# A change to a kernel

A Trainium2 kernel in Tile. Each change is traced through the code before it is run; then its result is given, and at the end why.

## The inputs

From the reference program:

~~~python
D_MODEL = 1024
BATCH = 1
SEQ = 512
DEPTH = 1
D_FF = 2816
D_PLE = 256
D_GMLP = D_MODEL
N_SGU_GROUPS = 4
CHUNK = 128
D_POOL = D_MODEL
POOL_WINDOWS = (2, 4, 8, 16)
N_POOL_GROUPS = len(POOL_WINDOWS)
D_IN = 2 * D_GMLP + D_POOL + 2 * D_MODEL
EPS = 1e-6
PLE_DIM = 256
D_MIX = D_MODEL
HEAD_DIM = 64
RMS_EPS = 1e-6
CONV_W = D_MIX // 4
CONV_K = 3
NSA_HEADS = 6
NSA_KV_HEADS = 2
NSA_GROUP = NSA_HEADS // NSA_KV_HEADS
NSA_W = NSA_HEADS * HEAD_DIM
NSA_KV_W = NSA_KV_HEADS * HEAD_DIM
CMP_BLOCK = 32
CMP_STRIDE = 16
SLC_BLOCK = 64
SLC_TOPK = 16
WIN = 512
Q_BLOCK = 128
FORCE_SCORE = 1e4
DIL_PAIRS = ((128, 1), (512, 4), (2048, 16))
DIL_HEADS_PER_PAIR = 2
DIL_HEADS = DIL_HEADS_PER_PAIR * len(DIL_PAIRS)
DIL_W = DIL_HEADS * HEAD_DIM
DIL_BLOCK = 128
IN_SIZES = ((CONV_W,) * 4
            + (NSA_W,) + (NSA_KV_W,) * 6
            + (NSA_HEADS * 3, NSA_W)
            + (DIL_W,) * 4)
D_IN_2 = sum(IN_SIZES)
_drawn_inputs = setup_inputs
def setup_inputs(seed=0):
    out = dict(first_inputs(seed))
    for name, value in second_inputs(seed + 1).items():
        if name != "x":
            out[name + "_2"] = value
    return out
def setup_inputs(seed=0):
    import zlib
    import numpy as np
    out = dict(_drawn_inputs(seed))
    spreads = {}
    factors = {'ffn1_pre_g': 4.346,
     'ffn1_post_g': 6.114,
     'mix_pre_g': 3.965,
     'sgu_norm_g': 23.774,
     'sgu_b': 8.0,
     'pool_scale': 6.094,
     'mix_post_g': 4.649,
     'ffn2_pre_g': 7.28,
     'ffn2_post_g': 8.0,
     'ple_pre_g': 8.0,
     'ple_post_g': 5.193,
     'norm_mix_2': 3.697,
     'conv_b_2': 34.098,
     'cmp_pe_2': 3.257,
     'p_2': 4.297,
     'w_ple_gate_2': 6.116,
     'w_ple_proj_2': 4.275}
    for name, (base, spread) in spreads.items():
        noise = np.random.default_rng([zlib.crc32(name.encode()), seed]).standard_normal(out[name].shape)
        drawn = base * np.exp(spread * noise) if base else spread * noise
        out[name] = __import__('jax').numpy.asarray(drawn.astype(out[name].dtype))
    for name, factor in factors.items():
        out[name] = (out[name] * factor).astype(out[name].dtype)
    return out
~~~

## The kernel

This version passes the check below. Parts that the changes do not touch are left out, as marked.

~~~python
import contextlib
from contextlib import ExitStack
import concourse.bass as bass
import concourse.tile as tile
from concourse import mybir
from concourse.masks import make_identity
from concourse._compat import with_exitstack
F32 = mybir.dt.float32
F32R = mybir.dt.float32r
I32 = mybir.dt.int32
AF = mybir.ActivationFunctionType
OP = mybir.AluOpType
AX = mybir.AxisListType
P = 128
T = 512
D = 1024
DK = D // P
FF = 2816
FK = FF // P
EPS = 1e-6
NEG = -1e30
HALVES = ((0, 256), (256, 512))
ALL = ((0, 512),)
G_FFN1_PRE, G_FFN1_POST, G_MIX_PRE, G_SGU, G_POOL, G_MIX_POST = 0, 8, 16, 24, 32, 40
G_FFN2_PRE, G_FFN2_POST, G_PLE_PRE, G_PLE_POST, G_MIX2 = 48, 56, 64, 72, 80
G_CONVW, G_CONVB = 88, 94
C_AB, C_AC, C_AH, C_AZ = 0, 256, 512, 768
C_NQ, C_KC, C_VC, C_KS, C_VS, C_KW, C_VW, C_G = 1024, 1408, 1536, 1664, 1792, 1920, 2048, 2176
C_NZ, C_DQ, C_DK, C_DV, C_DZ = 2194, 2578, 2962, 3346, 3730
class Weights:
    def __init__(self, nc, pool, ahead, bufs, raw_bufs, act):
        self.nc, self.pool, self.ahead, self.bufs, self.raw_bufs = nc, pool, ahead, bufs, raw_bufs
        self.act = act
        self.plan, self.ready, self.made, self.used = [], {}, 0, 0
        self.raws, self.specs = {}, []
    def add(self, pieces, nk, ncols, units):
        r = len(self.specs)
        self.specs.append((pieces, nk, ncols))
        for u in units or [None]:
            self.plan.append((r, u))
    def block(self, w, r0, nk, c0, ncols, split=128, act=False):
        src = w[r0:r0 + nk * P, c0:c0 + ncols].rearrange("(k p) c -> p k c", p=P)
        self.add([(0, src)], nk, ncols,
                 None if act else [(0, nk, c, c + split) for c in range(0, ncols, split)])
    def _raw(self, r):
        if r not in self.raws and r < len(self.specs):
            pieces, nk, ncols = self.specs[r]
            t = self.pool.tile([P, 2048], F32, tag="raw", name=f"raw{r}", bufs=self.raw_bufs)
            v = t[:, :nk * ncols].rearrange("p (k c) -> p k c", c=ncols)
            for off, src in pieces:
                self.nc.sync.dma_start(v[:, :, off:off + src.shape[2]], src)
            self.raws[r] = v
        return self.raws.get(r)
    def split(self, hi, lo, src):
        self.nc.scalar.activation(hi, src, AF.Copy)
        self.nc.vector.tensor_tensor(lo, src, hi.bitcast(F32), op=OP.subtract)
    def split_act(self, src):
        if not isinstance(src, list):
            per = 512 // src.shape[2]
            src = [src[:, k:k + per, :] for k in range(0, src.shape[1], per)]
        res = []
        for s in src:
            n, w = s.shape[1], s.shape[2]
            hi, lo = (self.act(F32R)[:, :n * w].rearrange("p (k c) -> p k c", c=w) for _ in range(2))
            self.split(hi, lo, s)
            res += [(hi[:, i, :], lo[:, i, :]) for i in range(n)]
        return res
    def load_act(self, n):
        for r in sorted({r for r, u in self.plan[self.made:] if u is None})[:n]:
            pieces, nk, ncols = self.specs[r]
            per = 512 // ncols
            self.raws[r] = []
            for k in range(0, nk, per):
                v = self.act(F32)[:, :per * ncols].rearrange("p (k c) -> p k c", c=ncols)
                for off, src in pieces:
                    self.nc.sync.dma_start(v[:, :, off:off + src.shape[2]], src[:, k:k + per, :])
                self.raws[r].append(v)
    def make_act(self):
        n = next(n for n in range(self.made, len(self.plan))
                 if self.plan[n][1] is None and n not in self.ready)
        self.ready[n] = self.split_act(self.raws[self.plan[n][0]])
    def _make(self):
        n = self.made
        self.made += 1
        if n in self.ready:
            return
        r, u = self.plan[n]
        v = self._raw(r)
        self._raw(r + 1)
        if u is None:
            self.ready[n] = self.split_act(v)
            return
        k0, k1, c0, c1 = u
        nk, w = k1 - k0, c1 - c0
        hi = self.pool.tile([P, 1024], F32R, tag="wh", name=f"wh{n}", bufs=self.bufs)
        lo = self.pool.tile([P, 1024], F32R, tag="wl", name=f"wl{n}", bufs=self.bufs)
        hi = hi[:, :nk * w].rearrange("p (k c) -> p k c", c=w)
        lo = lo[:, :nk * w].rearrange("p (k c) -> p k c", c=w)
        self.split(hi, lo, v[:, k0:k1, c0:c1])
        self.ready[n] = [(hi[:, k, :], lo[:, k, :]) for k in range(nk)]
    def ensure(self, n):
        while self.made < min(self.used + n, len(self.plan)):
            self._make()
    def fill(self, n):
        while (self.made < min(self.used + n, len(self.plan))
               and self.plan[self.made][1] is not None):
            self._make()
    def next(self, fill=True):
        self.ensure(1)
        n = self.used
        self.used += 1
        if fill:
            self.fill(self.ahead)
        return self.ready.pop(n)
@with_exitstack
def kernel_body(ctx: ExitStack, tc: tile.TileContext, a: dict, out: bass.AP):
    nc = tc.nc
    ctx.enter_context(tc.manual_schedule())
    a = {n: (v[0] if len(v.shape) > 1 and v.shape[0] == 1 else v) for n, v in a.items()}
    cp = ctx.enter_context(tc.tile_pool(name="consts", bufs=1))
    ap_ = ctx.enter_context(tc.tile_pool(name="acts", bufs=58))
    tp = ctx.enter_context(tc.tile_pool(name="tmps", bufs=8))
    sp = ctx.enter_context(tc.tile_pool(name="smalls", bufs=12))
    wp = ctx.enter_context(tc.tile_pool(name="weights", bufs=1))
    pp = ctx.enter_context(tc.tile_pool(name="psum", bufs=8, space=bass.MemoryType.PSUM))
    uid = [0]
    def nm(s):
        uid[0] += 1
        return f"{s}_{uid[0]}"
    def act(dt=F32):
        return ap_.tile([P, T], dt, tag="a", name=nm("a"))
    def tmp(dt=F32):
        return tp.tile([P, T], dt, tag="t", name=nm("t"))
    def small(n, dt=F32):
        w = 16 if n <= 16 else 96
        return sp.tile([P, w], dt, tag=f"s{w}", name=nm("s"), bufs=24 if w == 16 else 4)[:, :n]
    def psum():
        return pp.tile([P, 512], F32, tag="ps", name=nm("ps"))
    W = Weights(nc, wp, 3, 4, 2, act)
    def add_ffn(g, u, d, f0):
        for f in range(f0, FF, 256):
            W.block(a[g], 0, 8, f, 256, act=f == 0)
            W.block(a[u], 0, 8, f, 256, act=f == 0)
        for m in range(0, D, 256):
            for k0, nk in ((0, 8), (8, 8), (16, 6)):
                W.block(a[d], k0 * P, nk, m, 256)
    w2in = a["w_in_2"]
    def w2(c0, n, **kw):
        W.block(w2in, 0, 8, c0, n, **kw)
    def cols(w, c0, c1, act=False):
        for c in range(c0, c1, 256):
            W.block(w, 0, 8, c, 256, act=act)
    add_ffn("ffn1_w_gate", "ffn1_w_up", "ffn1_w_down", 256)
    cols(a["w_in"], 3 * D, 3 * D + 512, True)
    for c in range(4):
        src = a["w_in"][:, D + 256 * c:D + 256 * c + 256].rearrange("(k p) c -> p k c", p=P)
# ... lines 157 to 219 left out
    ident = cp.tile([P, P], F32, name="ident")
    make_identity(nc, ident)
    ones = cp.tile([P, 1], F32, name="ones")
    nc.vector.memset(ones, 1.0)
    mhalf = cp.tile([P, 4], F32, name="mhalf")
# ... lines 225 to 233 left out
    pads = [cp.tile([P, 16 + T], F32, name=f"pad{i}") for i in range(3)]
    for p in pads:
        nc.gpsimd.memset(p[:, :16], 0.0)
    G0 = cp.tile([P, 8], F32, name="gains0")
    G = cp.tile([P, 96], F32, name="gains")
    h = [cp.tile([P, T], F32, name=f"h{k}") for k in range(DK)]
    def gcol(g, k):
        return G[:, g + k:g + k + 1]
    def split_gain(src, gc, hi, lo):
        nc.scalar.activation(hi, src, AF.Copy, scale=gc)
        nc.vector.scalar_tensor_tensor(lo, src, gc, hi.bitcast(F32), op0=OP.mult, op1=OP.subtract)
    split = lambda src, hi, lo: W.split(hi, lo, src)
    def pair():
        return act(F32R), act(F32R)
    def power(col):
        nc.gpsimd.tensor_tensor(col, col, mhalf[:, :col.shape[1]], op=OP.pow)
    def col_to_row(col):
        ps = psum()
        for i in range(col.shape[1]):
            nc.tensor.transpose(ps[:, i * P:(i + 1) * P], col[:, i:i + 1].to_broadcast([P, P]), ident)
        return ps[:, :col.shape[1] * P]
    def mm_k(ps, parts, v, first, last, c0=0, t0=0, t1=T):
        (hi, lo), (xh, xl) = parts, v
        for j, (w, m) in enumerate(((hi, xh), (hi, xl), (lo, xh))):
            nc.tensor.matmul(ps[:, :t1 - t0], w[:, c0:c0 + P], m[:, t0:t1],
                             start=first and j == 0, stop=last and j == 2)
    def mm(ps, unit, xs, k0, first, last, c0=0, t0=0, t1=T):
        nk = len(unit)
        for k in range(nk):
            mm_k(ps, unit[k], xs[k0 + k], first and k == 0, last and k == nk - 1, c0, t0, t1)
    def mm_tok(ps, unit, xs, k0, i, first, last):
        nk = len(unit)
        for k in range(nk):
            (hi, lo), (xh, xl) = unit[k], xs[k0 + k]
            for j, (w, v) in enumerate(((hi, xh), (hi, xl), (lo, xh))):
                nc.tensor.matmul(ps[:, :w.shape[1]], v[:, i * P:(i + 1) * P], w,
                                 start=first and k == 0 and j == 0,
                                 stop=last and k == nk - 1 and j == 2)
    def unit_mm(xs):
        ps = S.slot if S.slot is not None else psum()
        S.slot = None
        side, S.side = S.side, []
        u = W.next(S.fill)
        for k in range(DK):
            mm_k(ps, u[k], xs[k], k == 0, k == DK - 1)
            for job in side[len(side) * k // DK:len(side) * (k + 1) // DK]:
                job()
        return ps
    def unit_mm_finish(xs):
        u = W.next(False)
        ps = psum()
        mm(ps, u[:4], xs, 0, True, False)
        S.finish[0]()
        mm(ps, u[4:], xs, 4, False, True)
        S.finish[1]()
        W.fill(W.ahead)
        return ps
    class Norm:
        def __init__(self):
            self.acc = act()
            self.row = act()
            self.seen = set()
            self.late = []
            self.col = [None] * 4
        def add(self, src, hf, eng, late=False):
            t0, t1 = HALVES[hf] if hf is not None else (0, T)
            new = {0, 1} if hf is None else {hf}
            if not new & self.seen:
                self.seen |= new
                nc.scalar.activation(self.acc[:, t0:t1], src, AF.Square)
            else:
                sq, acc = tmp()[:, :t1 - t0], self.acc[:, t0:t1]
                nc.scalar.activation(sq, src, AF.Square)
                self.late.append(lambda: eng.tensor_tensor(acc, acc, sq, op=OP.add))
                if not late:
                    self.flush()
        def flush(self):
            while self.late:
                self.late.pop(0)()
        def column(self, hf):
            ps = psum()
            for i in range(2):
                t = (2 * hf + i) * P
                nc.tensor.matmul(ps[:, i:i + 1], self.acc[:, t:t + P], ones, start=True, stop=True)
            c = small(2)
            nc.vector.tensor_scalar(c, ps[:, :2], 1.0 / D, EPS, op0=OP.mult, op1=OP.add)
            power(c)
            self.c = c
            for i in range(2):
                self.col[2 * hf + i] = c[:, i:i + 1]
        def to_row(self, hf):
            t0, t1 = HALVES[hf]
            nc.scalar.activation(self.row[:, t0:t1], col_to_row(self.c), AF.Copy)
    class State:
        pass
    S = State()
    S.slot, S.fill, S.side = None, True, []
    warm = psum()
    def warm_up(n):
        for _ in range(n):
            nc.tensor.transpose(warm[:, :P], ident, ident)
# ... lines 335 to 338 left out
    xs = [pair() for _ in range(DK)]
    units0 = [[], []]
    S.open = [psum() for _ in range(4)]
    def open_k(k, units, pss, xs, t0=0, t1=T, hf=0):
        for u in range(4):
            mm_k(pss[u][:, t0:t1], units[u // 2][k], xs[k], k == 0, k == DK - 1, (u % 2) * P, t0, t1)
    norm0 = Norm()
    prev = None
    for k in range(DK + 1):
# ... lines 348 to 353 left out
            if o == 0:
                for j in range(2):
                    units0[j] += W.split_act([raw0[j][q]])
        if k == 1:
            warm_up(4)
        if k:
            nc.scalar.activation(h[k - 1], prev, AF.Copy)
            norm0.add(h[k - 1], None, nc.vector)
            if k < DK:
                open_k(k - 1, units0, S.open, xs)
        prev = ps
    W.ensure(3)
    open_k(7, units0, S.open, xs)
    norm0.column(0)
    S.row, S.xs = norm0.row, xs
    pg = psum()
    nc.tensor.transpose(pg[:, :96], grow, ident[:96, :96])
    nc.vector.tensor_copy(G, pg[:, :96])
    for g in (G_FFN1_POST, G_FFN2_POST):
        nc.vector.tensor_scalar(G[:, g:g + 8], G[:, g:g + 8], 0.5, None, op0=OP.mult)
    S.finish = (lambda: (norm0.to_row(0), norm0.column(1)), lambda: norm0.to_row(1))
    def boundary(g_post, g_pre, f, fnorm, tail_mm, tail_evac, w0=0, w1=0):
        W.ensure(1)
        for p in tail_mm[0]:
            p()
        tail_evac(0)
        fnorm.flush()
        nn = Norm()
        xs = [None] * DK
        us = {}
        def chain(hf, step):
            t0, t1 = HALVES[hf]
            k = step
            if k < DK:
                us[k] = tmp()[:, :t1 - t0]
                (nc.gpsimd if k % 2 else nc.vector).tensor_tensor(
                    us[k], f[k][:, t0:t1], fnorm.row[:, t0:t1], op=OP.mult)
            nn.flush()
            k = step - 1
            if 0 <= k < DK:
                hk = h[k][:, t0:t1]
                nc.vector.scalar_tensor_tensor(hk, us.pop(k), gcol(g_post, k), hk, op0=OP.mult,
                                               op1=OP.add)
                nc.scalar.activation(xs[k][0][:, t0:t1], hk, AF.Copy, scale=gcol(g_pre, k))
            k = step - 2
            if 0 <= k < DK:
                hk = h[k][:, t0:t1]
                nc.vector.scalar_tensor_tensor(xs[k][1][:, t0:t1], hk, gcol(g_pre, k),
                                               xs[k][0][:, t0:t1].bitcast(F32), op0=OP.mult,
                                               op1=OP.subtract)
                nn.add(hk, hf, nc.gpsimd, True)
        b = tail_mm[1]
        for p in b[:2 + w0]:
            p()
        fnorm.column(0)
        W.ensure(2)
        b[2 + w0]()
        fnorm.to_row(0)
        for p in b[3 + w0:]:
            p()
        for k in range(DK):
            xs[k] = pair()
        for step in range(5):
            chain(0, step)
        tail_evac(1)
        units = [W.next(False), W.next(False)]
        pss = [psum() for _ in range(4)]
        opens = lambda hf, ks: [open_k(k, units, pss, xs, *HALVES[hf]) for k in ks]
        chain(0, 5)
        fnorm.flush()
        chain(0, 6)
        opens(0, range(3 + w1))
        fnorm.column(1)
        for step in range(7, 10):
            chain(0, step)
        opens(0, (3 + w1,))
        fnorm.to_row(1)
        opens(0, range(4 + w1, 5))
        for step in range(8):
            chain(1, step)
        opens(0, (5, 6, 7))
        opens(1, (0, 1))
        nn.flush()
        nn.column(0)
        for step in range(8, 10):
            chain(1, step)
        nn.flush()
        W.ensure(2)
        opens(1, (2, 3, 4, 5, 6))
        nn.to_row(0)
        opens(1, (7,))
        S.xs, S.row, S.norm, S.open = xs, nn.row, nn, pss
        S.finish = (lambda: nn.column(1), lambda: nn.to_row(1))
    def ffn(g_post, g_pre, extra=None):
        xs, row = S.xs, S.row
        hid = []
        def gate_evac(ps):
            s = tmp()
            nc.vector.tensor_tensor(s, ps, row, op=OP.mult)
            nc.scalar.activation(s, s, AF.Silu)
            nc.gpsimd.tensor_tensor(s, s, row, op=OP.mult)
            return s
        def up_evac(ps, s):
            nc.vector.tensor_tensor(s, ps, s, op=OP.mult)
            hid.append(pair())
            split(s, *hid[-1])
        for fp in range(1, FK // 2):
            sil = []
            for j in range(2):
                ps = unit_mm_finish(xs) if fp == 1 and j == 0 else unit_mm(xs)
                if fp == 1 and j == 0:
                    for i in range(2):
                        sil.append(gate_evac(S.open[i]))
                    for i in range(2):
                        up_evac(S.open[2 + i], sil[i])
                    sil = []
                sil.append(gate_evac(ps))
            for j in range(2):
                up_evac(unit_mm(xs), sil[j])
        if extra is not None:
            S.load()
        f = [act() for _ in range(DK)]
        fnorm = Norm()
        for mp in range(3):
            if mp == 1 and extra is not None:
                extra()
            pss = [psum(), psum()]
            for k0 in (0, 8, 16):
                for j in range(2):
                    mm(pss[j], W.next(), hid, k0, k0 == 0, k0 == 16)
            for j in range(2):
                nc.scalar.activation(f[2 * mp + j], pss[j], AF.Copy)
                for hf, (t0, t1) in enumerate(HALVES):
                    fnorm.add(pss[j][:, t0:t1], hf, nc.gpsimd)
        pss = [[psum(), psum()] for _ in range(2)]
        for j in range(2):
            u = W.next()
            for hf, (t0, t1) in enumerate(HALVES):
                mm(pss[hf][j], u, hid, 0, True, False, t0=t0, t1=t1)
        us = [W.next(False) for _ in range(4)]
        def part(x, hf, k):
            t0, t1 = HALVES[hf]
            mm(pss[hf][x % 2], us[x][k:k + 4], hid, 8 + 8 * (x // 2) + k, False, x > 1 and k == 4,
               t0=t0, t1=t1)
        def tail_evac(hf):
            t0, t1 = HALVES[hf]
            for j in range(2):
                fnorm.add(pss[hf][j][:, :256], hf, nc.vector, True)
            for j in range(2):
                nc.scalar.activation(f[6 + j][:, t0:t1], pss[hf][j][:, :256], AF.Copy)
        boundary(g_post, g_pre, f, fnorm,
                 [[lambda x=x, hf=hf, k=k: part(x, hf, k) for x in range(4) for k in (0, 4)]
                  for hf in range(2)], tail_evac)
    def staged(stages, items, extra=None, flush=None):
        for step in range(len(items) + len(stages) - 1):
            if flush is not None:
                flush()
            for j, stage in reversed(list(enumerate(stages))):
                if 0 <= step - j < len(items):
                    stage(*items[step - j])
            if extra and step in extra:
                extra[step]()
    def last_units(n, src, evac):
        us = [W.next(False) for _ in range(n)]
        pss = [[psum()[:, t0:t1] for _ in range(n)] for t0, t1 in HALVES]
        def part(j, hf, k):
            t0, t1 = HALVES[hf]
            mm(pss[hf][j], us[j][k:k + 4], src, k, k == 0, k == 4, t0=t0, t1=t1)
        def tail_evac(hf):
            staged(evac, [(8 - n + j, pss[hf][j], hf) for j in range(n)])
        return [[lambda j=j, hf=hf, k=k: part(j, hf, k) for j in range(n) for k in (0, 4)]
                for hf in range(2)], tail_evac
    def mixer():
        xs, row = S.xs, S.row
        wsT, bbc, ws_raw = act(), act(), act()
        nc.gpsimd.dma_start(ws_raw.rearrange("p (g s) -> p g s", g=4),
                            a["sgu_w"].rearrange("g t s -> t g s"))
        nc.gpsimd.affine_select(ws_raw, ws_raw, pattern=[[0, 4], [-1, P]], base=0,
                                channel_multiplier=1, compare_op=OP.is_ge, fill=0.0)
        nc.gpsimd.dma_start(bbc, bass.AP(tensor=a["sgu_b"].tensor, offset=a["sgu_b"].offset,
                                         ap=[[0, P], [1, T]]))
# ... lines 535 to 538 left out
        def sig(ps):
            s = act()
            nc.vector.tensor_tensor(s, ps, row, op=OP.mult)
            nc.scalar.activation(s, s, AF.Sigmoid)
            return s
        vn = [[act(), act()] for _ in range(4)]
        for c in range(4):
            pss = [psum(), psum()]
            for hf in range(2):
                if hf == 0:
                    us = [W.next(False), W.next(False)]
                    W.fill(2)
                for i in range(2):
                    t = 2 * hf + i
                    for q in range(2):
                        mm_tok(pss[hf][:, 256 * i:256 * i + 256], us[q], xs, 4 * q, t, q == 0, q == 1)
                    if c == 0 and hf == 0:
                        S.finish[i]()
                if c == 0 and hf == 0:
                    for ps in S.open:
                        sga.append(sig(ps))
                    norm = S.norm
            for hf in range(2):
                for i in range(2):
                    t = 2 * hf + i
                    nc.scalar.activation(vn[t][c // 2][:, 256 * (c % 2):256 * (c % 2) + 256],
                                         pss[hf][:, 256 * i:256 * i + 256], AF.Gelu_apprx_tanh,
                                         scale=norm.col[t])
        for m in range(4):
            sga.append(sig(unit_mm(xs)))
        ps = psum()
        for g in range(4):
            nc.tensor.transpose(ps[:, g * P:(g + 1) * P], ws_raw[:, g * P:(g + 1) * P], ident)
        nc.scalar.activation(wsT, ps, AF.Copy)
        for i in range(4):
            st = small(12)
            for c in range(2):
                nc.vector.bn_stats(st[:, 6 * c:6 * c + 6], vn[i][c])
            mv = small(2)
            nc.vector.bn_aggr(mv, st.rearrange("p (c s) -> p c s", c=2))
            r = small(1)
            nc.vector.tensor_scalar(r, mv[:, 1:2], EPS, None, op0=OP.add)
# ... lines 581 to 600 left out
        us = []
        def u_evac(ps):
            u = act()
            nc.vector.tensor_tensor(u, ps, row, op=OP.mult)
            nc.scalar.activation(u, u, AF.Gelu_apprx_tanh)
            us.append(u)
# ... lines 607 to 621 left out
        def pool_diff(m, w, cpad, cur):
            d = tmp()
            nc.vector.scalar_tensor_tensor(d, cur[:, 16:], 1.0 / w, cpad[:, 16:], op0=OP.mult,
                                           op1=OP.subtract)
            nc.vector.tensor_tensor(d[:, :w - 1], cur[:, 16:16 + w - 1], icnt[:, :w - 1], op=OP.mult)
            nc.vector.tensor_tensor(d[:, :w - 1], d[:, :w - 1], cpad[:, 16:16 + w - 1],
                                    op=OP.subtract)
            diff[m] = pair()
            split(d, *diff[m])
        for m in range(DK):
            u_evac(unit_mm(xs))
            if m >= 2:
                gated(m - 2, us[m - 2])
        sums = []
        for m in range(4):
            ps = unit_mm(xs)
            if m < 2:
                gated(6 + m, us[6 + m])
            if m:
                pool_diff(*sums.pop())
# ... lines 642 to 660 left out
        for j in range(2):
            u = W.next()
            for g in range(4):
                ps = psum()
                mm(ps, u[2 * g:2 * g + 2], diff, 2 * g, True, True)
                m = 2 * g + j
                bs[m] = pair()
# ... lines 668 to 678 left out
        f = [act() for _ in range(DK)]
        fnorm = Norm()
        def square(m, ps, hf, late=True):
            fnorm.add(ps, hf, nc.vector, late)
        def copy(m, ps, hf):
            t0, t1 = HALVES[hf]
            nc.scalar.activation(f[m][:, t0:t1], ps, AF.Copy)
        for m in range(5):
            ps = unit_mm(y)
            for hf, (t0, t1) in enumerate(HALVES):
                square(m, ps[:, t0:t1], hf, False)
            nc.scalar.activation(f[m], ps, AF.Copy)
        boundary(G_MIX_POST, G_FFN2_PRE, f, fnorm, *last_units(3, y, (square, copy)))
    def load_p(src):
        raw = [act(), act()]
        for i in range(2):
            nc.gpsimd.dma_start(raw[i].rearrange("p (i c) -> p i c", i=2),
                                src[i * 256:(i + 1) * 256].rearrange("(i p) c -> p i c", p=P))
        return raw
    def split_p(raw):
        res = []
        for k in range(2):
            ps = psum()
            for i in range(4):
                o = (i % 2) * 256 + k * P
                nc.tensor.transpose(ps[:, i * P:(i + 1) * P], raw[i // 2][:, o:o + P], ident)
            res.append(pair())
            split(ps, *res[-1])
        return res
    def ple():
        xs, row = S.xs, S.row
        ps_ = S.p
        e = []
        for q in range(2):
            u = W.next()
            if q == 0:
                W.load_act(2)
            for j in range(4):
                ps = psum()
                mm(ps, u, ps_, 0, True, True, c0=j * P)
                t = act()
                nc.scalar.activation(t, ps, AF.Copy)
                e.append(t)
                if q == 0 and j in (1, 3):
                    S.finish[j // 2]()
            W.make_act()
        fnorm = Norm()
        live = {}
        def scaled_gate(m, ps, hf):
            t0, t1 = HALVES[hf] if hf is not None else (0, T)
            live[m] = tmp()[:, :t1 - t0]
            nc.vector.tensor_tensor(live[m], ps, row[:, t0:t1], op=OP.mult)
        def sigmoid(m, ps, hf):
            nc.scalar.activation(live[m], live[m], AF.Sigmoid)
        def product(m, ps, hf):
            t0, t1 = HALVES[hf] if hf is not None else (0, T)
            nc.vector.tensor_tensor(e[m][:, t0:t1], live.pop(m), e[m][:, t0:t1], op=OP.mult)
        def square(m, ps, hf):
            t0, t1 = HALVES[hf] if hf is not None else (0, T)
            fnorm.add(e[m][:, t0:t1], hf, nc.gpsimd if hf is None else nc.vector, True)
        stages = (scaled_gate, sigmoid, product, square)
        W.fill(4)
        staged(stages, [(m, S.open[m], None) for m in range(4)], None, fnorm.flush)
        boundary(G_PLE_POST, G_MIX2, e, fnorm, *last_units(4, xs, stages), 1, 0)
    def second():
        xs, row = S.xs, S.row
        fill, late = [], []
        def F(n=1):
            for _ in range(n):
                rest()
                if fill:
                    fill.pop(0)()
        def rest():
            for job in [late.pop(0) for _ in range(len(late))]:
                job()
        def scaled(ps, func=None):
            t = act()
            nc.vector.tensor_tensor(t, ps, row, op=OP.mult)
            if func is not None:
                nc.scalar.activation(t, t, func)
            return t
        def feat(func=None):
            return scaled(unit_mm(xs), func)
        def score(ps, passes, i, n0, n1):
            for j, (q, k, wide) in enumerate(passes):
                n = max(n1 - n0, 256) if wide else n1 - n0
                nc.tensor.matmul(ps[:, :n], q[:, i * P:(i + 1) * P], k[:, n0:n0 + n],
                                 start=j == 0, stop=j == len(passes) - 1)
        def masked(ps, i, n0, n1, mask, mx, dst):
            nc.vector.tensor_tensor_reduce(dst, ps[:, :n1 - n0], mask, op0=OP.add, op1=OP.min,
                                           scale=-0.125, scalar=3e38, accum_out=mx[:, i:i + 1])
        def causal_scores(passes, mask):
            t = [act() for _ in range(3)]
            ss = [t[0][:, 384:512], t[1][:, 0:256], t[0][:, 0:384], t[2]]
            mx = small(4)
            p01 = psum()
            pss = [p01[:, 0:256], p01[:, 256:512], psum(), psum()]
            for i in range(4):
                score(pss[i], passes, i, 0, (i + 1) * P)
            for i in range(4):
                masked(pss[i], i, 0, (i + 1) * P, mask[:, 384 - i * P:], mx, ss[i])
            return ss, mx
        def exps(ss, mx):
            den = small(4)
            for i in range(4):
                nc.scalar.activation(ss[i], ss[i], AF.Exp, bias=mx[:, i:i + 1], scale=-1.0,
                                     accum_out=den[:, i:i + 1])
            return den
        def scale_rows(ss, wt, n=2):
            for i in range(4):
                (nc.gpsimd if i < n else nc.vector).tensor_scalar(ss[i], ss[i], wt[:, i:i + 1], None, op0=OP.mult)
        def transposes(ss):
            pts = [psum() for _ in range(3)]
            for j in range(4):
                o = 256 if j == 3 else 0
                for i in range(j, 4):
                    nc.tensor.transpose(pts[min(j, 2)][:, o + (i - j) * P:o + (i - j + 1) * P],
                                        ss[i][:, j * P:(j + 1) * P], ident)
            return pts
        def transposed(ss=None, pts=None):
            res = []
            pts = pts or transposes(ss)
            for j in range(3):
                n = (4 - j) * P if j < 2 else 384
                ph, pl = act(F32R)[:, :n], act(F32R)[:, :n]
                split(pts[j][:, :n], ph, pl)
                if j < 2:
                    res += [(j, ph), (j, pl)]
                else:
                    res += [(2, ph[:, :256]), (2, pl[:, :256]), (3, ph[:, 256:]), (3, pl[:, 256:])]
            return res
        def values(po, pts, vst, b, first, last):
            if last:
                pts = pts[:1] + pts[2:] + pts[1:2]
            for x, (j, t) in enumerate(pts):
                nc.tensor.matmul(po[:, j * P:], vst[j][:, b * P:(b + 1) * P], t,
                                 start=first and x == 0, stop=last and x == len(pts) - 1)
        def join(t, po, e):
            dst, oth = slice(64 * e, 64 * e + 64), slice(64 - 64 * e, 128 - 64 * e)
            nc.scalar.activation(t[dst, :], po[oth, :], AF.Copy)
            nc.vector.tensor_tensor(t[dst, :], po[dst, :], t[dst, :], op=OP.add)
        def gated(t, z, eng=nc.vector):
            eng.tensor_tensor(t, t, z, op=OP.mult)
            return t
        y = [None] * DK
        def put(c, t):
            y[c] = pair()
            split(t, *y[c])
        w1, cw2, pecol = [], cp.tile([64, 3, 64], F32, name="cw2"), cp.tile([P, 32], F32, name="pecol")
        def load_cmp():
            perow = tmp()[0:32, :P]
            nc.gpsimd.dma_start(perow, a["cmp_pe_2"].rearrange("s (j l) e -> (s j) (l e)", l=2))
            for s in range(2):
                w1.append([act(), act()])
                for q in range(2):
                    nc.gpsimd.dma_start(
                        w1[s][q].rearrange("p (j f) -> p j f", j=8),
                        a["cmp_w1_2"][s, q * D:(q + 1) * D].rearrange("(j p) f -> p j f", p=P))
            for i, s in enumerate((0, 0, 1)):
                nc.gpsimd.dma_start(cw2[:, i, :], a["cmp_w2_2"][s])
            return perow
        kx, s1 = [], []
        def kv_raw(raw):
            k = [act(), act()]
            nc.vector.tensor_copy(k[0][0:64, :], raw[0:64, :])
            nc.scalar.activation(k[0][64:128, 0:T - 1], raw[0:64, 1:T], AF.Copy)
            nc.scalar.activation(k[1][0:64, :], raw[64:128, :], AF.Copy)
            nc.vector.tensor_copy(k[1][64:128, 0:T - 1], raw[64:128, 1:T])
            kx.append(k)
# ... lines 848 to 868 left out
        kcT = cp.tile([P, 64], F32, name="kcT")
# ... lines 870 to 892 left out
        def keys(br, raw):
            for g in range(2):
                rows = slice(64 * g, 64 * g + 64)
                hh, ll = act(F32R), act(F32R)
                nc.scalar.activation(hh[0:64, :], raw[rows, :], AF.Copy)
                nc.scalar.activation(hh[64:128, :], raw[rows, :], AF.Copy)
                for half in (slice(0, 64), slice(64, 128)):
                    nc.vector.tensor_tensor(ll[half, :], raw[rows, :], hh[rows, :].bitcast(F32),
                                            op=OP.subtract)
                kst[br, g] = (hh, ll)
# ... lines 903 to 919 left out
        gates = cp.tile([P, 4, 18], F32, name="gates")
        def split_values(v, dst):
            d = dst.rearrange("p (b x e) -> p b x e", b=4, x=2)
            split(v, d[:, :, 0], d[:, :, 1])
# ... lines 924 to 941 left out
        ps = unit_mm_finish(xs)
        norm = S.norm
        S.perow = load_cmp()
# ... lines 945 to 958 left out
        ps = unit_mm(xs)
# ... lines 960 to 963 left out
        ps = unit_mm(xs)
# ... lines 965 to 969 left out
        ps = psum()
# ... lines 971 to 974 left out
        def conv_b(c):
            conv["b", c] = feat()
            nc.gpsimd.tensor_tensor(conv["b", c], conv["b", c], conv["z", c], op=OP.mult)
# ... lines 978 to 981 left out
            def taps():
                nc.vector.tensor_scalar(o, z[:, 2:], G[:, G_CONVW + 4 + c:G_CONVW + 5 + c],
                                        G[:, G_CONVB + c:G_CONVB + c + 1], op0=OP.mult, op1=OP.add)
                for tap in (1, 0):
                    nc.vector.scalar_tensor_tensor(
                        o, z[:, tap:tap + T], G[:, G_CONVW + 2 * tap + c:G_CONVW + 2 * tap + c + 1],
                        o, op0=OP.mult, op1=OP.add)
                nc.gpsimd.tensor_tensor(o, o, conv["b", c], op=OP.mult)
                late.append(lambda: put(c, o))
            late.append(taps)
        dq, dk, dz, nz = [], [], [], []
        def dqk(lst, ps):
            raw = scaled(ps)
            if lst:
                lst.append(pair())
                p = lst[-1]
                late.append(lambda: split(raw, *p))
            else:
                lst.append(raw)
# ... lines 1001 to 1012 left out
        def cmp_mm(g):
            pe = [psum(), psum()]
            for r in range(3):
                hd = 3 * g + r
                rows = slice(64 * (hd % 2), 64 * (hd % 2) + 64)
                for i in range(4):
                    S.side.append(lambda hd=hd, r=r, rows=rows, i=i: nc.tensor.matmul(
                        pe[hd % 2][:, r * P + 32 * i:r * P + 32 * i + 32],
                        nq[hd // 2][rows, i * P:(i + 1) * P],
                        kcT[rows, 32 * g:32 * g + 32], start=True, stop=True))
            return pe
# ... lines 1024 to 1036 left out
        def cmp_probs(g, sc):
# ... lines 1038 to 1048 left out
            return st.rearrange("p r i n -> p i r n")
        def cmp_transpose(g, st):
            ps = psum()
            for i in range(4):
                nc.tensor.transpose(ps[0:96, i * P:(i + 1) * P], st[:, i], ident)
            pcT[g] = pair()
            split(ps[0:96, :], *[t[0:96, :] for t in pcT[g]])
        jobs = [(hd, b) for hd in range(6) for b in range(2)]
        def nsa_scores(n):
            hd, b = jobs[n]
            g = hd // 3
            ss, mx = causal_scores([(qst[hd], k, True) for k in kst["sw"[b], g]], zmask)
            return ss, mx
        def nsa_scale(n, ss, den):
            hd, b = jobs[n]
            nc.vector.reciprocal(den, den)
            nc.vector.tensor_tensor(den, den, gates[:, :, 3 * hd + 1 + b], op=OP.mult)
            scale_rows(ss, den)
        po, joined = {}, {}
        def nsa_values_mm(n, pts):
            hd, b = jobs[n]
            g = hd // 3
            if b == 0:
                po[hd] = psum()
            else:
                for t in pcT[g]:
                    nc.tensor.matmul(po[hd], vblk[g][:, hd % 3].rearrange("p x e -> p (x e)"),
                                     t[0:96, :], start=False, stop=False)
            values(po[hd], pts, vst, 2 * b + g, b == 0, b == 1)
        def nsa_join(n):
            hd, b = jobs[n]
            if b == 1:
                c = hd // 2
                if hd % 2 == 0:
                    joined[c] = act()
                join(joined[c], po.pop(hd), hd % 2)
                if hd % 2:
                    t = gated(joined.pop(c), nz[c], nc.gpsimd)
                    late.append(lambda: put(2 + c, t))
        smask, dvst, dv, dvps = [], [], [], []
        dist = []
        def dil_distance():
            dist.append(ap_.tile([P, T], I32, tag="a", name="dist"))
            nc.gpsimd.iota(dist[0], pattern=[[-1, T]], base=T, channel_multiplier=1)
        def dil_masks():
            for dil in (4, 16):
                it = dist[0] if dil > 4 else ap_.tile([P, T], I32, tag="a", name="dist4")
                nc.vector.tensor_scalar(it, dist[0], dil - 1, None, op0=OP.bitwise_and)
                m = act()
                nc.vector.tensor_scalar(m, it, 0.0, NEG, op0=OP.not_equal, op1=OP.mult)
                nc.gpsimd.affine_select(m, m, pattern=[[-1, T]], base=384, channel_multiplier=1,
                                        compare_op=OP.is_ge, fill=NEG)
                smask.append(m)
        def dv_mm():
            dvps.extend(psum() for _ in range(4))
            for q in range(4):
                u = W.next()
                for i in range(4):
                    mm_tok(dvps[i], u, xs, 2 * q, i, q == 0, q == 3)
        def dv_parts():
            dvst.extend(act(F32R) for _ in range(4))
            dv.append(act())
            for i in range(4):
                c = norm.col[i]
                t = tmp()[:, :256]
                nc.vector.tensor_scalar(t, dvps[i][:, P:384], c, None, op0=OP.mult)
                nc.vector.tensor_scalar(dv[0][:, i * P:(i + 1) * P], dvps[i][:, :P], c, None,
                                        op0=OP.mult)
                split_values(t.rearrange("p (b e) -> p b e", b=4), dvst[i])
# ... lines 1118 to 1130 left out
        S.fill = False
# ... lines 1132 to 1158 left out
        S.fill = True
# ... lines 1160 to 1164 left out
        S.p2raw = load_p(a["p_2"])
        e2 = [[None, None] for _ in range(4)]
        e2u = []
        def e2_part(c, i):
            if i == 0:
                e2u.append(W.next(False))
            ps = psum()
            mm_tok(ps, e2u[c], S.p2, 0, i, True, True)
            e2[i][c] = act()
            nc.scalar.activation(e2[i][c], ps, AF.Copy)
# ... lines 1175 to 1177 left out
        opened = []
        def open_out(k, first=False, last=False):
            if not opened:
                W.ensure(2)
                opened.extend([[W.next(False), W.next(False)], [psum() for _ in range(4)]])
            for u in range(4):
                mm_k(opened[1][u], opened[0][u // 2][k], y[k], first, last, (u % 2) * P)
# ... lines 1185 to 1208 left out
        def dil_scale(sets, dens):
            den = dens[0]
            nc.vector.tensor_tensor(den, den, dens[1], op=OP.add)
            nc.vector.tensor_tensor(den, den, dens[2], op=OP.add)
            nc.vector.reciprocal(den, den)
            for i, ss in enumerate(sets):
                scale_rows(ss, den, 2 if i else 0)
# ... lines 1216 to 1229 left out
        def band_values(j, pf):
            rows = slice(64 * j, 64 * j + 64)
            pband = psum()
            for i in range(4):
                n = 2 if i else 1
                for x in range(n):
                    kt = i - n + 1 + x
                    o = (2 * (i % 2) + x) * P
                    nc.tensor.matmul(pband[rows, i * P:(i + 1) * P],
                                     dv[0][:, kt * P + 64 * j:kt * P + 64 * j + 64],
                                     pf[i // 2][:, o:o + P], start=x == 0, stop=x == n - 1)
            nc.vector.tensor_tensor(yd[0][rows, :], pband[rows, :], dz[0][rows, :], op=OP.mult)
        pts, yd = {}, [act() for _ in range(3)]
        def dil_values(j, x):
            po = psum()
            values(po, pts.pop((j, x)), dvst, 2 * x + j, True, True)
            join(yd[1 + x], po, j)
# ... lines 1247 to 1258 left out
        S.p2 = split_p(S.p2raw)
# ... lines 1260 to 1282 left out
        return y, e2, opened[1]
    def tail_block(y, e2, pss):
        hs = [pair() for _ in range(DK)]
        W.ensure(3)
        def evac(m, ps, hf):
            t0, t1 = HALVES[hf] if hf is not None else (0, T)
            nc.vector.tensor_tensor(h[m][:, t0:t1], h[m][:, t0:t1], ps, op=OP.add)
            split(h[m][:, t0:t1], hs[m][0][:, t0:t1], hs[m][1][:, t0:t1])
# ... lines 1291 to 1295 left out
        tail_mm, tail_evac = last_units(2, y, (evac,))
        for hf in range(2):
# ... lines 1298 to 1307 left out
        for _ in range(4):
            g1 += W.next(False)
        for i in range(4):
            ss = small(3)
            os = [act(), act()]
            def finish(c, c0, c1, ps, x):
                s = tmp()[:, :c1 - c0]
                nc.scalar.activation(s, ps, AF.Sigmoid)
                nc.vector.tensor_tensor(s, s, e2[i][c][:, c0:c1], op=OP.mult)
                ph = psum()[:, :c1 - c0]
                for k in range((c1 - c0) // P):
                    nc.tensor.transpose(ph[:, k * P:(k + 1) * P],
                                        h[4 * c + c0 // P + k][:, i * P:(i + 1) * P], ident)
                o = os[c][:, c0:c1]
                nc.vector.tensor_tensor(o, ph, s, op=OP.add)
                nc.scalar.activation(s, o, AF.Square, accum_out=ss[:, x:x + 1])
# ... lines 1324 to 1341 left out
    def p_parts():
        S.p = split_p(S.praw)
    S.load = lambda: setattr(S, "praw", load_p(a["p"]))
# ... lines 1345 to 1347 left out
_INS = ["x", "p", "ffn1_pre_g", "ffn1_w_gate", "ffn1_w_up", "ffn1_w_down", "ffn1_post_g",
# ... lines 1349 to 1353 left out
def kernel(**inputs):
# ... lines 1355 to 1359 left out
    for name in _INS:
# ... lines 1361 to 1364 left out
        args[name] = nc.dram_tensor(f"in_{name}_dram", v.shape, mybir.dt.from_np(v.dtype),
                                    kind="ExternalInput").ap()
    o = nc.dram_tensor("out_0_dram", (1, T, D), F32, kind="ExternalOutput").ap()
# ... lines 1368 to 1372 left out
~~~

## The check

Each version is built for the chip and then run in the instruction-level simulator with its race detector on. The run must end, and the outputs must be finite and agree with the reference within bounds. A version can fail by a data race, a semaphore race, a deadlock, NaN or inf, wrong values, a read of memory that it has not written, or a refusal by the build. The simulator fills memory that was never written with NaN and refuses most reads of bytes that still belong to an earlier tile. Tile gives a tile its slot at its first write; tiles of one tag take their slots in the order in which the code first writes them, while other ready work may be reordered; a deadlock over slots is found when the kernel is built.

## Change 1, to the kernel above

~~~diff
--- before.py
+++ after.py
@@ -65,8 +65,8 @@
             self.split(hi, lo, s)
             res += [(hi[:, i, :], lo[:, i, :]) for i in range(n)]
         return res
-    def load_act(self, n):
-        for r in sorted({r for r, u in self.plan[self.made:] if u is None})[:n]:
+    def load_act(self, n, skip=0):
+        for r in sorted({r for r, u in self.plan[self.made:] if u is None})[skip:skip + n]:
             pieces, nk, ncols = self.specs[r]
             per = 512 // ncols
             self.raws[r] = []
@@ -372,7 +372,9 @@
     for g in (G_FFN1_POST, G_FFN2_POST):
         nc.vector.tensor_scalar(G[:, g:g + 8], G[:, g:g + 8], 0.5, None, op0=OP.mult)
     S.finish = (lambda: (norm0.to_row(0), norm0.column(1)), lambda: norm0.to_row(1))
-    def boundary(g_post, g_pre, f, fnorm, tail_mm, tail_evac, w0=0, w1=0):
+    def boundary(g_post, g_pre, f, fnorm, tail_mm, tail_evac, w0=0, w1=0, hooks=None):
+        hooks = hooks or {4: [lambda: tail_evac(1)], 5: [fnorm.flush]}
+        hook = lambda n: [job() for job in hooks.get(n, [])]
         W.ensure(1)
         for p in tail_mm[0]:
             p()
@@ -406,22 +408,24 @@
         for p in b[:2 + w0]:
             p()
         fnorm.column(0)
+        hook("column")
         W.ensure(2)
         b[2 + w0]()
         fnorm.to_row(0)
+        hook("row")
         for p in b[3 + w0:]:
             p()
         for k in range(DK):
             xs[k] = pair()
         for step in range(5):
             chain(0, step)
-        tail_evac(1)
+            hook(step)
         units = [W.next(False), W.next(False)]
         pss = [psum() for _ in range(4)]
         opens = lambda hf, ks: [open_k(k, units, pss, xs, *HALVES[hf]) for k in ks]
-        chain(0, 5)
-        fnorm.flush()
-        chain(0, 6)
+        for step in (5, 6):
+            chain(0, step)
+            hook(step)
         opens(0, range(3 + w1))
         fnorm.column(1)
         for step in range(7, 10):
@@ -472,6 +476,7 @@
                 up_evac(unit_mm(xs), sil[j])
         if extra is not None:
             S.load()
+            W.load_act(2, 2)
         f = [act() for _ in range(DK)]
         fnorm = Norm()
         for mp in range(3):
@@ -709,19 +714,21 @@
         xs, row = S.xs, S.row
         ps_ = S.p
         e = []
-        for q in range(2):
-            u = W.next()
-            if q == 0:
-                W.load_act(2)
-            for j in range(4):
-                ps = psum()
-                mm(ps, u, ps_, 0, True, True, c0=j * P)
-                t = act()
-                nc.scalar.activation(t, ps, AF.Copy)
-                e.append(t)
-                if q == 0 and j in (1, 3):
-                    S.finish[j // 2]()
-            W.make_act()
+        def proj(u, j):
+            ps = psum()
+            mm(ps, u, ps_, 0, True, True, c0=j * P)
+            e.append(act())
+            nc.scalar.activation(e[-1], ps, AF.Copy)
+        S.finish[0]()
+        u = W.next(False)
+        W.ensure(3)
+        nc.scalar.activation(tmp()[:, :1], ones, AF.Sigmoid)
+        proj(u, 0)
+        proj(u, 1)
+        S.finish[1]()
+        proj(u, 2)
+        proj(u, 3)
+        u = W.next(False)
         fnorm = Norm()
         live = {}
         def scaled_gate(m, ps, hf):
@@ -737,9 +744,27 @@
             t0, t1 = HALVES[hf] if hf is not None else (0, T)
             fnorm.add(e[m][:, t0:t1], hf, nc.gpsimd if hf is None else nc.vector, True)
         stages = (scaled_gate, sigmoid, product, square)
-        W.fill(4)
-        staged(stages, [(m, S.open[m], None) for m in range(4)], None, fnorm.flush)
-        boundary(G_PLE_POST, G_MIX2, e, fnorm, *last_units(4, xs, stages), 1, 0)
+        staged(stages, [(m, S.open[m], None) for m in range(4)],
+               {n: (lambda n=n: proj(u, n)) for n in range(4)}, fnorm.flush)
+        fnorm.flush()
+        W.make_act()
+        W.ensure(4)
+        W.make_act()
+        us = [W.next(False) for _ in range(4)]
+        pss = [[psum()[:, t0:t1] for _ in range(4)] for t0, t1 in HALVES]
+        def part(j, hf, k):
+            t0, t1 = HALVES[hf]
+            mm(pss[hf][j], us[j][k:k + 4], xs, k, k == 0, k == 4, t0=t0, t1=t1)
+        def tail_evac(hf):
+            staged(stages, [(4 + j, pss[hf][j], hf) for j in range(4)])
+        def st(j, *which):
+            return [lambda n=n: stages[n](4 + j, pss[1][j], 1) for n in which]
+        boundary(G_PLE_POST, G_MIX2, e, fnorm,
+                 [[lambda j=j, hf=hf, k=k: part(j, hf, k) for j in range(4) for k in (0, 4)]
+                  for hf in range(2)], tail_evac, 1, 0,
+                 {"column": st(0, 0, 1, 2, 3), "row": [fnorm.flush] + st(1, 0, 1), 0: st(1, 2, 3),
+                  1: [fnorm.flush], 2: st(2, 0, 1), 3: st(2, 2, 3), 4: [fnorm.flush] + st(3, 0, 1),
+                  5: st(3, 2, 3), 6: [fnorm.flush]})
     def second():
         xs, row = S.xs, S.row
         fill, late = [], []
~~~

### Trace

1. The diff, hunk by hunk.
 - `load_act(self, n, skip=0)`: picks act specs `[skip:skip + n]`; fills tiles of tag "a" by DMA on the sync queue.
 - `boundary(..., hooks=None)`: a default dict for the old `tail_evac(1)` and `fnorm.flush`, plus calls at "column", "row" and steps 0 to 6.
 - `ffn`: adds `W.load_act(2, 2)` after `S.load()`, before `f`, when `extra` is given.
 - `ple`: removes `W.load_act(2)`; `S.finish` moves; `proj` writes one PSUM bank and one "a" tile; a one-column Sigmoid goes into a tmp tile.
 - `ple`: `staged` gets `proj(u, n)` as extras; two `make_act` calls; explicit `us`, `pss`, `part`, `tail_evac`, and the hook table.

2. `load_act` with skip. Question: are the chosen specs the right ones? The list is the act specs in `plan[self.made:]`. In the ffn that precedes `ple`, the gate's first two units are consumed by `open_k` as `units[u // 2][k]` with columns up to 256 and k up to 7. That is 8×256 = 2048 columns, more than the 1024 of a `wh` tile, so those two are act units, and they stand first in the list. Skipping 2 gives the two that the boundary after `ple` consumes. `fill` stops at a None unit, so `made` has not passed the gate's pair. Later `make_act` passes the list in `self.raws` to `split_act`, which accepts it. The selection holds; the call site that passes `p_parts` is left out, but `S.p` is read by `ple`.

3. Default hooks. Step 4 runs `tail_evac(1)` after `chain(0, 4)`, and step 5 runs `fnorm.flush` after `chain(0, 5)`. Between the old `tail_evac(1)` and `chain(0, 5)` stood only `W.next`, `psum()` and a lambda. The two `W.next(False)` now follow the hook exactly as before. The ffn and mixer boundaries are unaltered.

4. Hook table for `ple`. With `w0=1`, `b[:3]` issues j0k0, j0k4, j1k0. "column" evacuates j=0, complete. `b[3]` is j1k4, then "row" evacuates j=1, complete. The rest of b precedes steps 2 to 5, which read j=2 and j=3. `live[5]` is set at "row" and popped at step 0; `live[6]` at 2 and 3; `live[7]` at 4 and 5. The last square is flushed at step 6, before `fnorm.column(1)`. Chain 0 reads only columns 0 to 256 of `e`, written by the full-width `staged` for `e[0]` to `e[3]` and by `tail_evac(0)` for `e[4]` to `e[7]`; the hooks write columns 256 to 512. No unordered or unwritten read appears here.

5. `ple` order. `S.finish[0]()` is `nn.column(1)`, after the boundary's last `nn.flush()`; `S.finish[1]()` is `to_row(1)`, ahead of `scaled_gate`. Extras at steps 0 to 3 append e[4..7]; `product` at step 2 reads e[0]. `S.open` holds 4 banks; column, row and proj take transient ones, and all of `S.open` is read in `staged` before the eight tail banks are written. This is consistent.

6. Slots of tag "a": `acts` has `bufs=58`. Question: does the earlier load fit in `ffn`? Size of the load: `per = 512 // 256 = 2`, k = 0, 2, 4, 6, so 4 tiles per spec and 8 for two specs. Their last readers are the splits in `make_act`, now called in `ple`, long after `ffn`.

7. Live "a" tiles before the change, in the down projection. `hid`: 2 + 2 pairs per fp for 10 trips gives 22 pairs, 44 tiles. Every mp reads all of them (`k0` 0, 8, 16 with nk 8, 8, 6), and so do the tail parts, so none is released until the last tail matmul. `f` reaches 8, `fnorm.acc` 1, `fnorm.row` 1 (written by `to_row(0)` amid the tail), `S.p` 2 pairs, 4. Sum 44 + 8 + 1 + 1 + 4 = 58, exactly the pool. `praw` (2) leaves before `f` is full. The 16 tiles of `xs` and `nn.acc` come only after all of b is issued.

8. After the change, run in first-write order. After the gate and up loop: hid 44. `S.load` adds 2, giving 46. `load_act` adds 8, giving 54. mp = 0 writes f[0], acc, f[1]: 57. At mp = 1, `extra()` runs `split_p`: first `hi` takes slot 58, and `lo` would be the 59th. Question: can something be released? The transposes for k = 1 need only a PSUM bank and `praw`, so TensorE can go on past k = 0 and `praw`'s two slots come free: 57 − 2 = 55. Then the four tiles of `S.p` need 59. The fourth, the `lo` of the second pair, finds no slot.

9. Could any other tile yield it? The old `row` and `xs` are already not counted. The two f tiles are read in the boundary; acc in `fnorm.column`; the first three of `S.p` in `ple`; the 8 loaded tiles in `make_act` in `ple`; hid by the down matmuls. So only the completion of all down matmuls, or something still later, frees a slot.

10. Could TensorE finish the down matmuls while VectorE waits? `split` puts every weight's `lo` on `nc.vector`, behind the blocked subtract; the kernel enters `tc.manual_schedule()`, so VectorE issues its instructions in the order written. With `ahead` 3 and `bufs` 4 the prepared units cannot cover the 18 of mp = 1 to 3 and the tail. The matmuls wait for weights, the weights for VectorE, VectorE for a slot, the slot for the matmuls. Even with `S.p` set aside, the end would need 44 + 8 + 8 + 2 = 62.

11. Could the loads take their slots later? Tiles of one tag are first written in code order, and `W.load_act(2, 2)` stands ahead of `f` and of `split_p`'s pairs. The DMAs find free slots (54 ≤ 58), so they hold them.

12. Remaining place: `tmp()[:, :1]` receives Sigmoid of `ones`, a 1-column SBUF operand on ScalarE, and is never read. It is legal on both sides and releases at once.

13. Weighing: hooks, PSUM order and `e` indices close. The slot count of tag "a" in the ffn with `extra` does not: eight tiles held across a phase that already used all 58. The shortage holds on every schedule, and the forecast is a deadlock over slots found at the build.

Verdict before the run: it deadlocks (chance of passing: 5 in 100).

### Result

The version deadlocked.

~~~text
DeadlockException: Deadlock detected!
Tile raw93_7818 (needed by I-7819, InstDMACopy from kernel.py::51) is waiting for a slot of tag 'raw' of pool 'weights' (bufs=2); all of that tag's slots are held by raw91_7684, raw92_7736.
Tile a_749_7785 (needed by I-7787, InstTensorTensor from kernel.py::56) is waiting for a slot of tag 'a' of pool 'acts' (bufs=58); all of that tag's slots are held by a_617_6202, a_618_6203, a_619_6207, a_620_6208, a_625_6280, a_626_6281, a_628_6316, a_629_6317, a_635_6418, a_636_6419, a_638_6454, a_639_6455, a_645_6556, a_646_6557, a_648_6592, a_649_6593, a_655_6694, a_656_6695, a_658_6730, a_659_6731, a_665_6832, a_666_6833, a_668_6868, a_669_6869, a_675_6970, a_676_6971, a_678_7006, a_679_7007, a_685_7108, a_686_7109, a_688_7144, a_689_7145, a_695_7246, a_696_7247, a_698_7282, a_699_7283, a [cut]
If the tiles on a line above must be live at the same time, raise bufs= for their tag or give some of them another tag.
  line 1393, in kernel: with tile.TileContext(nc) as tc:
~~~

## Trying a fix

Steps 8 and 11 found it. `a_749_7785` is the `lo` of `split_p`'s second pair: 44 `hid`, 8 loaded, `f[0]`, `f[1]`, `acc` and three tiles of `S.p` make the 58. The message's list is cut; `raw93_7818` queues behind. The load can take a place after the boundary's last `b` matmul has freed `hid`.

~~~diff
--- before.py
+++ after.py
@@ -477,5 +477,4 @@
         if extra is not None:
             S.load()
-            W.load_act(2, 2)
         f = [act() for _ in range(DK)]
         fnorm = Norm()
@@ -509,5 +508,8 @@
         boundary(g_post, g_pre, f, fnorm,
                  [[lambda x=x, hf=hf, k=k: part(x, hf, k) for x in range(4) for k in (0, 4)]
-                  for hf in range(2)], tail_evac)
+                  for hf in range(2)], tail_evac,
+                 hooks={4: [lambda: tail_evac(1)]
+                        + ([lambda: W.load_act(2)] if extra is not None else []),
+                        5: [fnorm.flush]})
     def staged(stages, items, extra=None, flush=None):
         for step in range(len(items) + len(stages) - 1):
~~~

At step 4 every `b` matmul is issued, so `hid` drains. Then `f` 8, `S.p` 4, the gate pair 16, `xs` 16, two norms 4 and the load 8 total 56 of 58. `W.ensure(2)` has made the gate's pair, so skip 0 selects the specs that `make_act` needs. The remaining risks are left-out plan lines and a fault in `ple` that the build never reached; the count leaves only two slots of margin. Chance of passing: 86 in 100.

The patched version passed the check.

The pass confirms that the slots of `a` suffice and that `ple` builds and runs as changed; the patched version was not run on a chip. It cures the fault by letting the load wait for a drained pool. It gives up loading during the down projection, though the load still precedes `ple`; `skip` is now unused. `hid[0]` to `hid[7]` come free earlier, but the gate pair, made by `W.ensure(1)` and `W.ensure(2)` in the boundary, takes 16 slots.

## Why change 1 failed

The deciding rule: a tile takes its slot at its first write, tiles of one tag in code order, as the check says, and keeps it until its last access. A load that is read only in `ple` therefore adds its eight tiles to every stage between. The kernel runs under `tc.manual_schedule()`, which keeps VectorE in the order written, so one subtract without a slot also stops the weight splits behind it, on which the down matmuls and the release of `hid` depend.

Before the change the load stood in `ple`, with `hid` gone. In the patched version it stands behind the last `b` matmul in code order. Those matmuls use units already made, so its wait for slots can end.

On a chip. The build stops while the instructions are being ordered, so no program exists and nothing reaches a chip.

The trace in hindsight. The forecast of a deadlock was right. Step 8 decided it, down to the very tile.

Step 7 is false: "none is released until the last tail matmul". `hid[0]` to `hid[7]`, 16 tiles, end with the tail's `k0 = 0` products, since `part` starts at `hid[8]`. So its sum is false too: with all of `hid` held, the old peak is 44 + 6 + 1 + 4 = 55. The step also left out the gate pair's 16 tiles. With them the old count reaches 57, in the boundary, at the end of `W.ensure(2)`: `hid[8]` to `hid[21]` 28, gate pair 16, `f` 8, `acc` 1, `S.p` 4.

Step 9's "completion of all down matmuls" shares the error about `hid`. Step 10's "the end would need 44 + 8 + 8 + 2 = 62" should be 44 + 8 + 6 + 1 = 59 without `S.p`; its "mp = 1 to 3" should be `mp` 1 and 2.

Step 2 leaned on plan lines that are left out; counting the `nm` names up to `a_749` confirms eight loaded tiles. Steps 3 to 5 agree with the patched version's pass.

To carry over. When a load is moved earlier in a nearly full pool, list each held tile's last reader by index and add up the slots at every first write until the load's own reader. Place it where the work that frees enough of them does not wait for the load or for anything queued behind it.
